# A change to a kernel

A Trainium2 kernel in Tile. Each change is traced through the code before it is run; then its result is given, and at the end why.

## The inputs

From the reference program:

~~~python
D_MODEL = 1024
BATCH = 1
SEQ = 1024
DEPTH = 1
ATT_HEADS = 16
ATT_KV_HEADS = 4
ATT_GROUP = ATT_HEADS // ATT_KV_HEADS
ATT_HEAD_DIM = 64
WINDOW = 128
DN_HEADS = 8
DN_HEAD_DIM = 128
CONV_K = 4
CHUNK = 64
D_FF = 4 * D_MODEL
ATT_Q_W = ATT_HEADS * ATT_HEAD_DIM
ATT_KV_W = ATT_KV_HEADS * ATT_HEAD_DIM
DN_W = DN_HEADS * DN_HEAD_DIM
IN_SPLITS = (ATT_Q_W, ATT_KV_W, ATT_KV_W, DN_W, DN_W, DN_W, DN_W, DN_HEADS, DN_HEADS, D_MODEL, D_MODEL)
D_IN = ATT_Q_W + 2 * ATT_KV_W + 4 * DN_W + 2 * DN_HEADS + 2 * D_MODEL
ALPHA = (2 * DEPTH) ** 0.25
BETA_INIT = (8 * DEPTH) ** -0.25
LN_EPS = 1e-5
RMS_EPS = 1e-6
ADA_SCALE = 0.2
kernel_name = "hybrid_swa_sink_gdn_parallel_deepnorm_adaln"
_drawn_inputs = setup_inputs
def setup_inputs(seed: int = 0) -> dict:
    key = jax.random.key(seed)
    ks = jax.random.split(key, 24)
    nrm = jax.random.normal
    L, D = DEPTH, D_MODEL
    dt = jnp.exp(jax.random.uniform(ks[8], (L, DN_HEADS), minval=np.log(1e-3), maxval=np.log(1e-1)))
    return {
        "x": nrm(ks[0], (BATCH, SEQ, D), jnp.float32),
        "c": nrm(ks[1], (BATCH, D), jnp.float32),
        "w_ada": nrm(ks[2], (L, D, 6 * D), jnp.float32) * (ADA_SCALE * D ** -0.5),
        "b_ada": nrm(ks[3], (L, 6 * D), jnp.float32) * 0.01,
        "w_in": nrm(ks[4], (L, D, D_IN), jnp.float32) * D ** -0.5,
        "conv_w": nrm(ks[5], (L, CONV_K, 3 * DN_W), jnp.float32) * CONV_K ** -0.5,
        "a_log": jnp.log(jax.random.uniform(ks[6], (L, DN_HEADS), minval=1.0, maxval=16.0)),
        "dt_bias": dt + jnp.log(-jnp.expm1(-dt)),
        "sinks": nrm(ks[7], (L, ATT_HEADS), jnp.float32),
        "dn_norm_w": 1.0 + 0.02 * nrm(ks[9], (L, DN_HEAD_DIM), jnp.float32),
        "w_oa": nrm(ks[10], (L, ATT_Q_W, D), jnp.float32) * ATT_Q_W ** -0.5,
        "w_ob": nrm(ks[11], (L, DN_W, D), jnp.float32) * DN_W ** -0.5,
        "w_out": nrm(ks[12], (L, D, D), jnp.float32) * (BETA_INIT * D ** -0.5),
        "ln1_g": 1.0 + 0.02 * nrm(ks[13], (L, D), jnp.float32),
        "ln1_b": 0.02 * nrm(ks[14], (L, D), jnp.float32),
        "w_ff1": nrm(ks[15], (L, D, D_FF), jnp.float32) * D ** -0.5,
        "b_ff1": 0.02 * nrm(ks[16], (L, D_FF), jnp.float32),
        "w_ff2": nrm(ks[17], (L, D_FF, D), jnp.float32) * (BETA_INIT * D_FF ** -0.5),
        "b_ff2": 0.02 * nrm(ks[18], (L, D), jnp.float32),
        "ln2_g": 1.0 + 0.02 * nrm(ks[19], (L, D), jnp.float32),
        "ln2_b": 0.02 * nrm(ks[20], (L, D), jnp.float32),
    }
def setup_inputs(seed=0):
    import zlib
    import numpy as np
    out = dict(_drawn_inputs(seed))
    spreads = {}
    factors = {'b_ada': 4.918,
     'sinks': 200.0,
     'dn_norm_w': 24.949,
     'ln1_b': 2.77,
     'b_ff1': 4.669,
     'b_ff2': 4.067,
     'ln2_g': 22.849,
     'ln2_b': 23.695,
     'w_oa': 4.531,
     'ln1_g': 2.677}
    for name, (base, spread) in spreads.items():
        noise = np.random.default_rng([zlib.crc32(name.encode()), seed]).standard_normal(out[name].shape)
        drawn = base * np.exp(spread * noise) if base else spread * noise
        out[name] = __import__('jax').numpy.asarray(drawn.astype(out[name].dtype))
    for name, factor in factors.items():
        out[name] = (out[name] * factor).astype(out[name].dtype)
    return out
~~~

## The kernel

This version passes the check below. Parts that the changes do not touch are left out, as marked.

~~~python
import heapq
from contextlib import ExitStack
import concourse.bass as bass
import concourse.tile as tile
from concourse import mybir
from concourse._compat import with_exitstack
from concourse.masks import make_identity
F32 = mybir.dt.float32
F32R = mybir.dt.float32r
BF16 = mybir.dt.bfloat16
AF = mybir.ActivationFunctionType
ALU = mybir.AluOpType
AX = mybir.AxisListType
PSUM = bass.MemoryType.PSUM
DRAM = bass.MemoryType.DRAM
P = 128
D = 1024
S = 1024
KT = D // P
NT = S // P
HALF = 512
D_FF = 4096
ALPHA = 2.0 ** 0.25
LN_EPS = 1e-5
RMS_EPS = 1e-6
NEG = -1e30
C_QA, C_KA, C_VA, C_DQ, C_DK, C_DV, C_Z, C_B, C_GA, C_GB = (
    0, 1024, 1280, 1536, 2560, 3584, 4608, 5632, 5648, 6672)
@with_exitstack
def hybrid_layer_kernel(ctx: ExitStack, tc: tile.TileContext,
# ... lines 31 to 40 left out
    V, A, G, T = nc.vector, nc.scalar, nc.gpsimd, nc.tensor
    const = ctx.enter_context(tc.tile_pool(name="const", bufs=1))
    wp = ctx.enter_context(tc.tile_pool(name="wp", bufs=4))
    big = ctx.enter_context(tc.tile_pool(name="big", bufs=1))
    ps = ctx.enter_context(tc.tile_pool(name="ps", bufs=2, space=PSUM))
    dram = ctx.enter_context(tc.tile_pool(name="dram", bufs=1, space=DRAM))
    def psum(tag, bufs, name=None):
        return ps.tile([P, HALF], F32, tag=tag, bufs=bufs, name=name or tag)
    def mm_tile():
        return psum("mm", 3)
    def bc(ap, shape):
        return ap.to_broadcast(shape)
    attn_d = dram.tile([KT, P, S], F32, name="attn_d")
    ta_d = dram.tile([KT, P, S], F32, name="ta_d")
    ga_d = dram.tile([KT, P, S], F32, name="ga_d")
    gb_d = dram.tile([KT, P, S], F32, name="gb_d")
    og_d = dram.tile([KT, P, S], F32, name="og_d")
    kt_d = dram.tile([8, P, S], F32, name="kt_d")
    kd_d = dram.tile([8, P, S], F32, name="kd_d")
    e_d = dram.tile([8, P, S], F32, name="e_d")
    re_d = dram.tile([8, P, S], F32, name="re_d")
    md_d = dram.tile([8, 2, NT, 64, 64], F32, name="md_d")
    l21_d = dram.tile([8, 64, NT, 64], F32, name="l21_d")
    tt_d = dram.tile([8, 2, NT, 64, 64], F32, name="tt_d")
    t_d = dram.tile([8, 2, NT, 64, 64], F32, name="t_d")
    r_d = dram.tile([NT, P, D], F32, name="r_d")
    gt_d = dram.tile([2, D], F32, name="gt_d")
    res_d = dram.tile([NT, P, D], F32, name="res_d")
    ident = const.tile([P, P], F32, name="ident")
    make_identity(nc, ident)
    ones = const.tile([P, P], F32, name="ones")
    V.memset(ones, 1.0)
    tri = const.tile([P, P], F32, name="tri")
    G.affine_select(out=tri, in_=ones, pattern=[[1, P]], compare_op=ALU.is_ge, fill=0.0,
                    base=0, channel_multiplier=-1)
    sgt = const.tile([P, P], F32, name="sgt")
    G.affine_select(out=sgt, in_=ones, pattern=[[-1, P]], compare_op=ALU.is_gt, fill=0.0,
                    base=0, channel_multiplier=1)
    amask = const.tile([P, 2 * P], F32, name="amask")
# ... lines 80 to 84 left out
    eps_ln = const.tile([P, 1], F32, name="eps_ln")
    V.memset(eps_ln, LN_EPS)
    eps_rms = const.tile([P, 1], F32, name="eps_rms")
    V.memset(eps_rms, RMS_EPS)
    eps_q = const.tile([P, 1], F32, name="eps_q")
    V.memset(eps_q, RMS_EPS * P * RMS_EPS)
    c_col = const.tile([P, KT], F32, name="c_col")
    nc.sync.dma_start(out=c_col, in_=c.rearrange("(k p) -> p k", p=P))
    rows_a = wp.tile([P, P], F32, tag="wl", name="rows_a")
    rows_b = wp.tile([P, P], F32, tag="wl", name="rows_b")
# ... lines 95 to 97 left out
    for src, n in ((b_ada, 48), (ln1_g, KT), (ln1_b, KT), (b_ff1, D_FF // P), (dn_norm_w, 1)):
# ... lines 99 to 101 left out
    cols = const.tile([P, P], F32, name="cols")
    convc = const.tile([P, P], F32, name="convc")
    for dst, src in ((cols, rows_a), (convc, rows_b)):
        t = psum("a", 2)
        T.transpose(t[:, 0:P], src, ident)
        V.tensor_copy(out=dst, in_=t[:, 0:P])
# ... lines 108 to 110 left out
    sinkc = const.tile([P, 16], F32, name="sinkc")
    nc.gpsimd.dma_start(out=sinkc, in_=sinks[None, :].partition_broadcast(P))
    dtb = const.tile([P, 8], F32, name="dtb")
    nc.gpsimd.dma_start(out=dtb, in_=dt_bias[None, :].partition_broadcast(P))
    alog = const.tile([P, 8], F32, name="alog")
    nc.gpsimd.dma_start(out=alog, in_=a_log[None, :].partition_broadcast(P))
    A.activation(out=c_col, in_=c_col, func=AF.Silu)
    def split(hi, lo, src):
        A.activation(out=hi, in_=src, func=AF.Copy)
        V.tensor_tensor(out=lo, in0=src, in1=hi.bitcast(F32), op=ALU.subtract)
    def load_raw(src, shape, spare):
        raw = wp.tile(shape, F32, tag="wr", name="wr", bufs=2)
        nc.sync.dma_start(out=raw, in_=src)
        return raw, shape, spare
    def parts_of(raw, shape, spare):
        if spare is None:
            return wp.tile(shape, F32R, tag="wh", name="wh"), wp.tile(shape, F32R, tag="wl", name="wl")
        return (big2.tile(shape, F32R, tag=f"h{spare}", name="swh"),
                big2.tile(shape, F32R, tag=f"l{spare}", name="swl"))
    def in_cols(w, col):
        return (w[:, col:col + P].rearrange("(k p) c -> p k c", p=P), [P, KT, P], None)
    Q = 256
    CH, NL = 2, 6
    NF = D_FF // P
    NC = (NF - NL) // CH
# ... lines 136 to 157 left out
    def ff2_rows(f, spare=None):
        return (w_ff2[f * P:(f + 1) * P, :], [P, D], spare)
# ... lines 160 to 167 left out
    AHEAD = 2
    def next_w(n=1):
        while len(ready) < n + AHEAD and (raws or wseq):
            if not raws:
                if wseq[0][2] is not None and len(ready) >= n:
                    break
                raws.append(load_raw(*wseq.pop(0)))
            r = raws.pop(0)
            hi, lo = parts_of(*r)
            split(hi, lo, r[0])
            ready.append((hi, lo))
        return [ready.pop(0) for _ in range(n)]
    def fm_unit(xh, xl):
        wh, wl = next_w()[0]
        res = []
        for half in range(2):
            sl = slice(half * HALF, (half + 1) * HALF)
            t = mm_tile()
            for k in range(KT):
                T.matmul(t, lhsT=wh[:, k, :], rhs=xh[k][:, sl], start=k == 0, stop=False)
                T.matmul(t, lhsT=wh[:, k, :], rhs=xl[k][:, sl], start=False, stop=False)
                T.matmul(t, lhsT=wl[:, k, :], rhs=xh[k][:, sl], start=False, stop=k == KT - 1)
            res.append(t)
        return res
    halves = [slice(0, HALF), slice(HALF, 2 * HALF)]
    events, count, order = [], [0], [0]
    def at(p, f, *args):
        order[0] += 1
        heapq.heappush(events, (p, order[0], f, args))
    def after(n, f, *args):
        at(count[0] + n, f, *args)
    def run_events(p):
        while events and events[0][0] <= p:
            _, _, f, args = heapq.heappop(events)
            f(*args)
    def drain_events():
        while events:
            count[0] = max(count[0], events[0][0])
            run_events(count[0])
    def stream_w():
        while len(raws) < 2 and wseq:
            raws.append(load_raw(*wseq.pop(0)))
        hi, lo = ready.pop(0)
        def part(hl, raw, p):
            split(hl[0][:, p], hl[1][:, p], raw[:, p])
        def start():
            if raws:
                r = raws.pop(0)
                hl = parts_of(*r)
                ready.append(hl)
                m = r[1][1] // 2
                for i in range(2):
                    after(16 * i, part, hl, r[0], slice(m * i, m * i + m))
        after(16, start)
        return hi, lo
    def stream_unit(xh, xl, done, interleave=False):
        wh, wl = stream_w()
        ts = [None, None]
        def step(half, k):
            sl = halves[half]
            if k == 0:
                ts[half] = mm_tile()
            for m in range(3):
                w, xx = ((wh, xh), (wh, xl), (wl, xh))[m]
                run_events(count[0])
                T.matmul(ts[half], lhsT=w[:, k, :], rhs=xx[k][:, sl], start=k == 0 and m == 0,
                         stop=k == KT - 1 and m == 2)
                count[0] += 1
        if interleave:
            for k in range(KT):
                for half in range(2):
                    step(half, k)
            for half in range(2):
                after(1, done, half, ts[half])
        else:
            for half in range(2):
                for k in range(KT):
                    step(half, k)
                after(1, done, half, ts[half])
    def ada_cols(pool, dst, lo, n, tag, plus, rows):
        ts = []
        for kh in range(2):
            t = wp.tile([P, 4, n], F32, tag=tag, name="adaw")
            nc.sync.dma_start(out=t, in_=w_ada[kh * 512:(kh + 1) * 512, lo:lo + n].rearrange("(k p) c -> p k c", p=P))
            ts.append(t)
        m = n // P
        if rows:
# ... lines 255 to 257 left out
            acc = pool.tile([1, n], F32, tag="adarow", name="adarow", bufs=2)
            A.activation(out=acc, in_=t[0:1, 0:n], func=AF.Copy)
        else:
            acc = pool.tile([P, n], F32, tag="adaacc", name="adaacc", bufs=2)
# ... lines 262 to 272 left out
        V.tensor_tensor(out=dst, in0=t[:, 0:m], in1=bada[:, lo // P:lo // P + m], op=ALU.add)
        if plus:
            V.tensor_scalar(out=dst, in0=dst, scalar1=1.0, scalar2=None, op0=ALU.add)
    sh2 = const.tile([P, KT], F32, name="sh2")
    sc2 = const.tile([P, KT], F32, name="sc2")
    sh1 = const.tile([P, KT], F32, name="sh1")
    sc1 = const.tile([P, KT], F32, name="sc1")
    uh = [big.tile([P, S], F32R, tag=f"h{k}", name=f"uh{k}") for k in range(KT)]
    ul = [big.tile([P, S], F32R, tag=f"l{k}", name=f"ul{k}") for k in range(KT)]
    gp_pool = tc.tile_pool(name="gp", bufs=2, side="right")
    gpool = gp_pool.__enter__()
    vhl_pool = tc.tile_pool(name="vhl", bufs=1, side="right")
    vp = vhl_pool.__enter__()
    vhl = vp.tile([P, NT, 4, P], F32R, name="vhl")
    pv_pool = tc.tile_pool(name="pv", bufs=1, side="right")
    pv = pv_pool.__enter__()
    NV = 272
    wvh = pv.tile([P, KT, NV], F32R, name="wvh")
    wvl = pv.tile([P, KT, NV], F32R, name="wvl")
    with tc.tile_pool(name="p0", bufs=1, side="right") as p0:
        wz = p0.tile([P, HALF], BF16, name="wz")
# ... lines 294 to 298 left out
        for kh in range(2):
            wv = p0.tile([P, 4, NV], F32, tag=f"wv{kh}", name="wv")
# ... lines 301 to 310 left out
        for t2 in range(NT // 2):
            tok2 = slice(2 * t2 * P, (2 * t2 + 2) * P)
            xts = []
            for i in range(2):
                xt = p0.tile([P, D], F32, tag="xin", name="xin", bufs=4)
                nc.sync.dma_start(out=xt, in_=x[(2 * t2 + i) * P:(2 * t2 + i + 1) * P, :])
                xts.append(xt)
            for q in range(4):
# ... lines 319 to 323 left out
                for j in range(2):
                    k = 2 * q + j
                    src = tp[:, 2 * j * P:(2 * j + 2) * P]
                    tm = p0.tile([P, 2 * P], F32, tag="utm", name="utm", bufs=4)
# ... lines 328 to 335 left out
    def small(name):
        return const.tile([P, NT, 8], F32, name=name)
# ... lines 338 to 340 left out
    def flat(t):
        return t.rearrange("p n h -> p (n h)")
    with tc.tile_pool(name="pa", bufs=2, side="right") as pa:
        if True:
            ba = pv.tile([P, NT, 16], F32, name="ba")
# ... lines 346 to 357 left out
            def tmp(name):
                return pv.tile([P, NT, 8], F32, name=name)
            A.activation(out=beta, in_=ba[:, :, 0:8], func=AF.Sigmoid)
            xs, y, r, z2, pl = (tmp(n) for n in ("xs", "y", "r", "z2", "pl"))
            ea = pv.tile([P, 8], F32, name="ea")
# ... lines 363 to 389 left out
            sel = pv.tile([64, 8, P], F32R, name="sel")
            selc = pv.tile([64, 8], F32, name="selc")
            V.tensor_tensor(out=selc, in0=ident[0:64, 0:8], in1=ident[0:64, 32:40], op=ALU.add)
            V.tensor_copy(out=sel, in_=bc(selc[:, :, None], [64, 8, P]))
            gT = pv.tile([64, S], F32R, name="gT")
            zer = pv.tile([64, 1], F32, name="zer")
# ... lines 396 to 404 left out
            def decays(h):
                re = pa.tile([P, S], F32, tag="re", name="re", bufs=1)
                e = pa.tile([P, S], F32, tag="e", name="e")
                dl = pa.tile([P, NT, P], F32, tag="dl", name="dl", bufs=1)
# ... lines 409 to 424 left out
        def conv(pool, pst, wi, dst, bufs):
            pad = pool.tile([P, S + 4], F32, tag="pad", name="pad", bufs=bufs)
            V.memset(pad[:, 0:3], 0.0)
            for half in range(2):
                A.activation(out=pad[:, 3 + half * HALF:3 + (half + 1) * HALF], in_=pst[half], func=AF.Copy)
                A.activation(out=dst[:, halves[half]], in_=pst[half], func=AF.Copy, scale=convw[:, 3, wi:wi + 1])
            for j in (2, 1, 0):
                V.scalar_tensor_tensor(out=dst, in0=pad[:, j:j + S], scalar=convw[:, j, wi:wi + 1], in1=dst,
                                       op0=ALU.mult, op1=ALU.add)
            A.activation(out=dst, in_=dst, func=AF.Silu)
        for h in range(8):
            kT = pa.tile([P, S], F32, tag="kT", name="kT")
# ... lines 437 to 439 left out
            junk = pa.tile([P, P], F32, tag="junk", name="junk")
# ... lines 441 to 455 left out
            kd = pa.tile([P, S], F32, tag="kd", name="kd", bufs=1)
            mt = pa.tile([P, NT, P], F32, tag="mt", name="mt", bufs=1)
            for half in range(2):
                V.tensor_tensor(out=kd[:, halves[half]].rearrange("p (n c) -> p n c", n=4),
                                in0=tps[half].rearrange("p (n c) -> p n c", n=4),
                                in1=bc(kdc[:, 4 * half:4 * half + 4, h:h + 1], [P, 4, P]), op=ALU.mult)
# ... lines 462 to 473 left out
            for b in range(2):
                r = slice(64 * b, 64 * b + 64)
                nc.gpsimd.dma_start(out=md_d[h, b].rearrange("n s c -> s n c"), in_=mt[r, :, r])
            nc.gpsimd.dma_start(out=l21_d[h], in_=mt[0:64, :, 64:128])
# ... lines 478 to 482 left out
    psol_pool = tc.tile_pool(name="psol", bufs=1)
    so = psol_pool.__enter__()
    pb_pool = tc.tile_pool(name="pb", bufs=2, side="right")
    pb = pb_pool.__enter__()
    M = so.tile([P, 64, 64], F32, name="M")
    Mf = M.rearrange("p s c -> p (s c)")
    nc.gpsimd.dma_start(out=Mf, in_=md_d.rearrange("h b n s c -> (h b n) (s c)"))
    def solve_init():
        V.memset(Mf[:, 0:4096:65], 1.0)
    def solve_step(s):
        w = 63 - s
        t = so.tile([P, 1024], F32, tag="st", name="stt", bufs=1)
        tv = t[:, 0:s * w].rearrange("p (a b) -> p a b", a=s)
        V.tensor_tensor(out=tv, in0=bc(M[:, 0:s, s:s + 1], [P, s, w]),
                        in1=bc(M[:, s:s + 1, s + 1:64], [P, s, w]), op=ALU.mult)
        V.tensor_tensor(out=M[:, 0:s, s + 1:64], in0=M[:, 0:s, s + 1:64], in1=tv, op=ALU.add)
    def solve_store():
        nc.gpsimd.dma_start(out=tt_d.rearrange("h b n s c -> (h b n) (s c)"), in_=Mf)
    def solve_store_t(q):
        t = so.tile([P, 16, 64], F32, tag="st", name="tc", bufs=1)
        V.tensor_copy(out=t, in_=M[:, :, 16 * q:16 * q + 16].rearrange("p s c -> p c s"))
        nc.gpsimd.dma_start(out=t_d.rearrange("h b n c s -> (h b n) (c s)")[:, q * 1024:(q + 1) * 1024],
                            in_=t.rearrange("p c s -> p (c s)"))
    SOL0, SOL1 = 60, 1130
    cost = [s * (63 - s) + 80 for s in range(1, 63)]
    at(SOL0, solve_init)
    acc_c = 0
    for s in range(1, 63):
        at(SOL0 + (SOL1 - SOL0) * acc_c // sum(cost), solve_step, s)
        acc_c += cost[s - 1]
    at(SOL1, solve_store)
    for q in range(4):
        at(SOL1 + 6 + 8 * q, solve_store_t, q)
    kks, qss, kraw = {}, {}, {}
    def k_done(u):
        t = pb.tile([P, S], F32, tag="ks", name="ks", bufs=1)
        kraw[u] = t
        def done(half, pt):
            A.activation(out=t[:, halves[half]], in_=pt, func=AF.Copy)
        return done
    def k_parts(u, i):
        t = kraw[u]
        hh = pb.tile([P, S], F32R, tag=f"khh{i}", name="khh", bufs=1)
        ll = pb.tile([P, S], F32R, tag=f"kll{i}", name="kll", bufs=1)
        r = slice(64 * i, 64 * i + 64)
        o = slice(64 - 64 * i, 128 - 64 * i)
        def part(sl):
            A.activation(out=hh[r, sl], in_=t[r, sl], func=AF.Copy)
            V.tensor_tensor(out=ll[r, sl], in0=t[r, sl], in1=hh[r, sl].bitcast(F32), op=ALU.subtract)
            A.activation(out=hh[o, sl], in_=t[r, sl], func=AF.Copy)
            V.tensor_copy(out=ll[o, sl], in_=ll[r, sl].bitcast(F32))
        for half in range(2):
            after(7 * half, part, halves[half])
        kks[2 * u + i] = (hh, ll)
    def q_done(j):
        qs = [pb.tile([P, S], F32R, tag=f"qs{i}", name="qs") for i in range(2)]
        qss[j] = qs
        def done(half, pt):
            sl = halves[half]
            for i in range(2):
                r = slice(64 * i, 64 * i + 64)
                o = slice(64 - 64 * i, 128 - 64 * i)
                A.activation(out=qs[i][r, sl], in_=pt[r], func=AF.Copy, scale=0.125)
                V.scalar_tensor_tensor(out=qs[i][o, sl], in0=pt[r], scalar=0.125,
                                       in1=qs[i][r, sl].bitcast(F32), op0=ALU.mult, op1=ALU.subtract)
        return done
    def gate_done(i):
        t = gpool.tile([P, S], F32, tag="gate", name="gate")
        def done(half, pt):
            A.activation(out=t[:, halves[half]], in_=pt, func=AF.Copy)
            if half == 1:
                nc.sync.dma_start(out=(ga_d if i < KT else gb_d)[i % KT], in_=t)
        return done
    att = {}
    def att_scores(s):
        j, n = s // 8, s % 8
        hh, ll = kks[j // 2]
        qs = qss[j]
        lo = max(n - 1, 0) * P
        W = (n + 1) * P - lo
        mo = 2 * P - W
        sc = psum("a", 2)
        sm = pb.tile([P, 2, 2 * P], F32, tag="sm", name="sm")
        st = pb.tile([P, 12], F32, tag="stat", name="stat")
        for i in range(2):
            o = sc[:, i * 2 * P:i * 2 * P + W]
            T.matmul(o, lhsT=qs[i][:, n * P:(n + 1) * P], rhs=hh[:, lo:lo + W], start=True, stop=False)
            T.matmul(o, lhsT=qs[i][:, n * P:(n + 1) * P], rhs=ll[:, lo:lo + W], start=False, stop=True)
        def top():
            for i in range(2):
                V.tensor_tensor_reduce(out=sm[:, i, 0:W], in0=sc[:, i * 2 * P:i * 2 * P + W],
                                       in1=amask[:, mo:mo + W], scale=1.0,
                                       scalar=sinkc[:, 2 * j + i:2 * j + i + 1], op0=ALU.add, op1=ALU.max,
                                       accum_out=st[:, i:i + 1])
            V.tensor_scalar(out=st[:, 2:4], in0=st[:, 0:2], scalar1=-1.0, scalar2=None, op0=ALU.mult)
            V.tensor_tensor(out=st[:, 4:6], in0=sinkc[:, 2 * j:2 * j + 2], in1=st[:, 0:2], op=ALU.subtract)
        def expo():
            for i in range(2):
                A.activation(out=sm[:, i, 0:W], in_=sm[:, i, 0:W], func=AF.Exp, bias=st[:, 2 + i:3 + i],
                             accum_out=st[:, 6 + i:7 + i])
            A.activation(out=st[:, 4:6], in_=st[:, 4:6], func=AF.Exp)
        def inv():
            V.tensor_tensor(out=st[:, 8:10], in0=st[:, 6:8], in1=st[:, 4:6], op=ALU.add)
            V.reciprocal(out=st[:, 10:12], in_=st[:, 8:10])
        def scale():
            for i in range(2):
                A.activation(out=sm[:, i, 0:W], in_=sm[:, i, 0:W], func=AF.Copy, scale=st[:, 10 + i:11 + i])
        after(5, top)
        after(12, expo)
        after(19, inv)
        after(22, scale)
        att[s] = sm, W // P
    def att_turn(s):
        sm, nb = att.pop(s)
        tp = psum("b", 2)
        for b in range(nb):
            for i in range(2):
                T.transpose(tp[:, (2 * b + i) * P:(2 * b + i + 1) * P], sm[:, i, b * P:(b + 1) * P], ident)
        F = nb * 2 * P
        ph = pb.tile([P, HALF], F32R, tag="ph", name="ph")
        pl_ = pb.tile([P, HALF], F32R, tag="pl", name="pl")
        def parts():
            A.activation(out=ph[:, 0:F], in_=tp[:, 0:F], func=AF.Copy)
            after(6, low)
        def low():
            V.tensor_tensor(out=pl_[:, 0:F], in0=tp[:, 0:F], in1=ph[:, 0:F].bitcast(F32), op=ALU.subtract)
        after(6, parts)
        att[s] = ph, pl_, nb
    def att_values(s):
# ... lines 612 to 618 left out
        bot = pb.tile([64, 256], F32, tag="bot", name="bot")
        def top():
            A.activation(out=bot, in_=av[64:128, 0:256], func=AF.Copy)
            after(4, join)
        def join():
            if n % 2 == 0:
                att["at"] = pb.tile([P, 2 * P], F32, tag="at", name="at")
            o = att["at"]
            for i in range(2):
                V.tensor_tensor(out=o[64 * i:64 * i + 64, (n % 2) * P:(n % 2 + 1) * P],
                                in0=av[0:64, i * P:(i + 1) * P], in1=bot[:, i * P:(i + 1) * P], op=ALU.add)
            if n % 2 == 1:
                nc.gpsimd.dma_start(out=attn_d[j, :, (n - 1) * P:(n + 1) * P], in_=o)
        after(5, top)
    def slot(s):
        return SLOT0 + SLOT * s
# ... lines 635 to 646 left out
    pce_pool = tc.tile_pool(name="pce", bufs=1)
# ... lines 648 to 650 left out
    def open_pc():
        nonlocal pc, pc_pool
        pb_pool.__exit__(None, None, None)
        vhl_pool.__exit__(None, None, None)
        pc_pool = tc.tile_pool(name="pc", bufs=2, side="right")
        pc = pc_pool.__enter__()
        for i in range(2):
            TTs.append(pc.tile([P, NT, P], F32, name=f"TT{i}", bufs=1))
            V.memset(TTs[i][64:128, :, 0:64], 0.0)
    OPEN = slot(63) + VAL + 15
    at(OPEN, open_pc)
    def big4(tag, dtype=F32, shape=None, bufs=2):
        return pc.tile(shape or [P, S], dtype, tag=tag, name=tag, bufs=bufs)
    def conv_done(pool, wi, dst):
        pads = []
        def done(half, pt):
            sl = halves[half]
            if half == 0:
                pads.append(pool.tile([P, S + 4], F32, tag="pad", name="pad", bufs=1))
                V.memset(pads[0][:, 0:3], 0.0)
            pad = pads[0]
            A.activation(out=pad[:, 3 + half * HALF:3 + (half + 1) * HALF], in_=pt, func=AF.Copy)
            A.activation(out=dst[:, sl], in_=pt, func=AF.Copy, scale=convw[:, 3, wi:wi + 1])
            def tap(j):
                V.scalar_tensor_tensor(out=dst[:, sl], in0=pad[:, j + half * HALF:j + (half + 1) * HALF],
                                       scalar=convw[:, j, wi:wi + 1], in1=dst[:, sl], op0=ALU.mult, op1=ALU.add)
            for j in range(3):
                after(4 + 3 * j, tap, 2 - j)
            after(13, lambda: A.activation(out=dst[:, sl], in_=dst[:, sl], func=AF.Silu))
        return done
    heads = [dict() for _ in range(8)]
    def chunk(n):
        return slice(n * P, (n + 1) * P)
    def hd_load(h):
        d = heads[h]
        d["kT"], d["kd"], d["E"], d["Re"] = big4("kT"), big4("kd"), big4("E"), big4("Re", bufs=1)
        TT = d["TT"] = TTs[h % 2]
# ... lines 688 to 697 left out
        for t, src in (("kT", kt_d), ("E", e_d), ("Re", re_d), ("kd", kd_d)):
            nc.sync.dma_start(out=d[t], in_=src[h])
        d["ssq"] = pc.tile([P, NT], F32, tag="ssq", name="ssq")
        d["sso"] = pc.tile([P, NT], F32, tag="sso", name="sso")
        d["vr"], d["o"] = big4("vr"), big4("o")
    def hd_z(h):
        d = heads[h]
        Z = d["Z"] = big4("Z", shape=[P, 4, 64], bufs=1)
        zp = psum("b", 2)
        for n in range(NT):
            r, o = slice(64 * (n % 2), 64 * (n % 2) + 64), slice(64 - 64 * (n % 2), 128 - 64 * (n % 2))
            m = n // 2
            T.matmul(zp[o, m * 64:(m + 1) * 64], lhsT=d["L21"][r, m, :], rhs=d["T1"][r, m, :], start=True, stop=True)
        after(2, lambda: A.activation(out=Z.rearrange("p n s -> p (n s)"), in_=zp[:, 0:256], func=AF.Copy))
    def hd_x(h):
        d = heads[h]
        TT, Z = d["TT"], d["Z"]
# ... lines 715 to 720 left out
        def put():
            for i in range(2):
                A.activation(out=TT[0:64, i::2, 64:128],
                             in_=xp[64 * i:64 * i + 64, 0:256].rearrange("p (n c) -> p n c", n=4), func=AF.Copy)
        after(2, put)
    def junk():
        return pc.tile([P, P], F32, tag="junk", name="junk")
    def hd_qturn(h, half):
        d = heads[h]
        tp = psum("b", 2)
        for j in range(4):
            T.transpose(tp[:, chunk(j)], d["qT"][:, chunk(4 * half + j)], ident)
        def sq(j):
            n = 4 * half + j
            A.activation(out=junk(), in_=tp[:, chunk(j)], func=AF.Square, accum_out=d["ssq"][:, n:n + 1])
        for j in range(4):
            after(2 + j, sq, j)
    def hd_kq(h, half):
        d = heads[h]
        kq = psum("b", 2)
        for j in range(4):
            cs = chunk(4 * half + j)
            T.matmul(kq[:, chunk(j)], lhsT=d["kT"][:, cs], rhs=d["qT"][:, cs], start=True, stop=True)
        def low(j):
            n = 4 * half + j
            V.scalar_tensor_tensor(out=d["E"][:, chunk(n)], in0=kq[:, chunk(j)], scalar=rk[:, n, h:h + 1],
                                   in1=d["E"][:, chunk(n)], op0=ALU.mult, op1=ALU.mult)
        def dec():
            sl = halves[half]
            V.tensor_tensor(out=d["qT"][:, sl], in0=d["qT"][:, sl], in1=d["Re"][:, sl], op=ALU.mult)
# ... lines 751 to 753 left out
    def hd_vturn(h, half):
        d = heads[h]
        tp = psum("b", 2)
        for j in range(4):
            T.transpose(tp[:, chunk(j)], d["vT"][:, chunk(4 * half + j)], ident)
        def put(j):
            n = 4 * half + j
            V.tensor_scalar(out=d["vr"][:, chunk(n)], in0=tp[:, chunk(j)], scalar1=irk[:, n, h:h + 1], scalar2=None,
                            op0=ALU.mult)
        for j in range(4):
            after(2 + j, put, j)
    def hd_a(h, n):
        d = heads[h]
        if n:
            kS = psum("a", 2)
            T.matmul(kS[:, 0:P], lhsT=d["kT"][:, chunk(n)], rhs=d["St"], start=True, stop=True)
            rhs = d["rhs"] = pc.tile([P, P], F32, tag="rhs", name="rhs")
            after(1, lambda: V.scalar_tensor_tensor(out=rhs, in0=kS[:, 0:P], scalar=negegc[:, n, h:h + 1],
                                                    in1=d["vr"][:, chunk(n)], op0=ALU.mult, op1=ALU.add))
        else:
            d["rhs"] = d["vr"][:, chunk(0)]
    def hd_b(h, n):
        d = heads[h]
        Wp = psum("a", 2)
        T.matmul(Wp[:, 0:P], lhsT=d["TT"][:, n, :], rhs=d["rhs"], start=True, stop=True)
        vn = d["vn"] = pc.tile([P, P], F32, tag="vn", name="vn")
        after(1, lambda: A.activation(out=vn, in_=Wp[:, 0:P], func=AF.Copy, scale=brk[:, n, h:h + 1]))
    def hd_c(h, n):
# ... lines 782 to 784 left out
        if n < NT - 1:
            sp = psum("a", 2)
            T.matmul(sp[:, 0:P], lhsT=d["kd"][:, cs], rhs=vn, start=True, stop=True)
            S2 = d["St"] = pc.tile([P, P], F32, tag="St", name="St")
            def state():
                if n:
                    V.scalar_tensor_tensor(out=S2, in0=S1, scalar=last[:, n, h:h + 1], in1=sp[:, 0:P],
                                           op0=ALU.mult, op1=ALU.add)
                else:
                    V.tensor_copy(out=S2, in_=sp[:, 0:P])
# ... lines 795 to 799 left out
        def put():
            A.activation(out=junk(), in_=op_[:, 0:P], func=AF.Square, accum_out=d["sso"][:, n:n + 1])
            V.tensor_copy(out=d["o"][:, cs], in_=op_[:, 0:P])
        after(4, put)
    def hd_norm(h):
        d = heads[h]
        fs = pc.tile([P, NT], F32, tag="fs", name="fs")
        V.tensor_scalar(out=fs, in0=d["ssq"], scalar1=RMS_EPS * P * P, scalar2=None, op0=ALU.mult)
        V.tensor_tensor(out=fs, in0=fs, in1=d["sso"], op=ALU.add)
        A.activation(out=fs, in_=fs, func=AF.Sqrt, scale=1.0 / P, bias=eps_q)
        def sc(n):
            if n == 0:
                V.reciprocal(out=fs, in_=fs)
            V.tensor_scalar(out=d["o"][:, chunk(n)], in0=d["o"][:, chunk(n)], scalar1=fs[:, n:n + 1], scalar2=None,
                            op0=ALU.mult)
        for n in range(NT):
            after(11 + n, sc, n)
    def hd_out(h, half):
        d = heads[h]
        tp = psum("b", 2)
        for j in range(4):
            T.transpose(tp[:, chunk(j)], d["o"][:, chunk(4 * half + j)], ident)
        def put():
            V.scalar_tensor_tensor(out=d["sz"][:, halves[half]], in0=tp, scalar=normw, in1=d["sz"][:, halves[half]],
                                   op0=ALU.mult, op1=ALU.mult)
            if half == 1:
                nc.gpsimd.dma_start(out=og_d[h], in_=d["sz"])
        after(2, put)
    def sz_done(h):
        def done(half, pt):
            if half == 0:
                heads[h]["sz"] = big4("sz")
            A.activation(out=heads[h]["sz"][:, halves[half]], in_=pt, func=AF.Silu)
        return done
    HOP = 6
    for h in range(8):
        b = Q0 + 144 * h
        at(max(b, OPEN + 1), hd_load, h)
        for half in range(2):
# ... lines 839 to 843 left out
        R = b + 140
# ... lines 845 to 850 left out
        at(R + 3 * HOP * NT + 24, hd_out, h, 1)
    ah, al, araw = [None] * KT, [None] * KT, [None] * KT
    def attn_load(k):
        ga, re = (gpool, "gate", 2), (pc, "Re", 1)
        pool, tag, n = (ga, ga, re, (pce, "pad", 1), (pce, "vT", 1), ga, ga, re)[k]
        araw[k] = pool.tile([P, S], F32, tag=tag, name="ar", bufs=n)
        nc.sync.dma_start(out=araw[k], in_=attn_d[k])
    def attn_split(k):
        ah[k] = big.tile([P, S], F32R, tag=f"h{k}", name="ah")
        al[k] = big.tile([P, S], F32R, tag=f"l{k}", name="al")
        for half in range(2):
            split(ah[k][:, halves[half]], al[k][:, halves[half]], araw[k][:, halves[half]])
    for h in range(8):
        heads[h]["qT"] = pce.tile([P, S], F32, tag="qT", name="qT", bufs=2)
        stream_unit(uh, ul, conv_done(pce, h, heads[h]["qT"]))
        heads[h]["vT"] = pce.tile([P, S], F32, tag="vT", name="vT")
# ... lines 867 to 873 left out
    def ada_load(f, kq):
        lo = (2, 5, 3, 4)[f // 2] * D + (f % 2) * HALF
        w2 = p2.tile([P, 2, HALF], F32, tag="adaq", name="adaq", bufs=3)
        nc.sync.dma_start(out=w2, in_=w_ada[kq * 256:(kq + 1) * 256, lo:lo + HALF]
                          .rearrange("(k p) c -> p k c", p=P))
        if kq == 0:
            accs[f] = p2.tile([P, HALF], F32, tag="adaacc", name="adaacc", bufs=3)
        for j in range(2):
            after(18 + 4 * j, ada_add, accs[f], w2[:, j, :], 2 * kq + j)
        if kq == 3:
            after(30, ada_part, f, accs[f])
    def ada_add(acc, w, k):
        if k == 0:
            V.tensor_scalar(out=acc, in0=w, scalar1=c_col[:, 0:1], scalar2=None, op0=ALU.mult)
        else:
            V.scalar_tensor_tensor(out=acc, in0=w, scalar=c_col[:, k:k + 1], in1=acc, op0=ALU.mult, op1=ALU.add)
    def ada_part(f, acc):
        sec, half = (2, 5, 3, 4)[f // 2], f % 2
        lo = sec * D + half * HALF
        t = psum("a", 2)
        if sec in (2, 5):
            b = p2.tile([1, HALF], F32, tag="adab", name="adab", bufs=1)
            nc.gpsimd.dma_start(out=b, in_=b_ada[None, lo:lo + HALF])
            T.matmul(t[0:1, :], lhsT=ones[:, 0:1], rhs=acc, start=True, stop=True)
            V.scalar_tensor_tensor(out=b, in0=t[0:1, :], scalar=1.0, in1=b, op0=ALU.add, op1=ALU.add)
            nc.gpsimd.dma_start(out=gt_d[f // 2:f // 2 + 1, halves[half]], in_=b)
        else:
            dst = (sh2 if sec == 3 else sc2)[:, 4 * half:4 * half + 4]
            for j in range(4):
                T.matmul(t[:, j:j + 1], lhsT=acc[:, j * P:(j + 1) * P], rhs=ones[:, 0:1], start=True, stop=True)
            V.tensor_tensor(out=dst, in0=t[:, 0:4], in1=bada[:, lo // P:lo // P + 4], op=ALU.add)
            if sec == 4:
                V.tensor_scalar(out=dst, in0=dst, scalar1=1.0, scalar2=None, op0=ALU.add)
# ... lines 907 to 910 left out
    def ya_done(f):
        t = gpool.tile([P, S], F32, tag="gate", name="ga")
        nc.gpsimd.dma_start(out=t, in_=ga_d[f])
        after(20, lambda: A.activation(out=t, in_=t, func=AF.Sigmoid))
        def done(half, pt):
            V.tensor_tensor(out=t[:, halves[half]], in0=pt, in1=t[:, halves[half]], op=ALU.mult)
            if half == 1:
                nc.gpsimd.dma_start(out=ta_d[f], in_=t)
        return done
    YA = Q0 + 48 * 24
    CLOSE = R + 3 * HOP * NT + 30
    oh, ol = [None] * KT, [None] * KT
    def og_load(k):
        raw = p2.tile([P, S], F32, tag="adaq", name="or", bufs=3)
        nc.sync.dma_start(out=raw, in_=og_d[k])
        oh[k] = big2.tile([P, S], F32R, tag=f"h{k}", name=f"oh{k}")
        ol[k] = big2.tile([P, S], F32R, tag=f"l{k}", name=f"ol{k}")
        for half in range(2):
            after(18 + 4 * half, lambda s: split(oh[k][:, s], ol[k][:, s], raw[:, s]), halves[half])
    def open_p2():
        nonlocal big2, p2, p2_pool
        pc_pool.__exit__(None, None, None)
        pce_pool.__exit__(None, None, None)
        big2 = ctx.enter_context(tc.tile_pool(name="big2", bufs=1))
        p2_pool = tc.tile_pool(name="p2", bufs=2, side="right")
        p2 = p2_pool.__enter__()
        uses = []
        for i in range(32):
            if i < KT:
                uses.append((og_load, i))
            uses.append((ada_load, i // 4, i % 4))
        for i, u in enumerate(uses):
            after(2 + 13 * i, *u)
    big2 = p2 = p2_pool = None
    at(CLOSE, open_p2)
    for f in range(KT):
        stream_unit(ah, al, ya_done(f), interleave=f == 0)
    mh, ml = [None] * KT, [None] * KT
    def yb_done(f):
        sg = gpool.tile([P, S], F32, tag="gate", name="sg")
        nc.gpsimd.dma_start(out=sg, in_=gb_d[f])
        after(16, lambda: A.activation(out=sg, in_=sg, func=AF.Sigmoid))
        ta = p2.tile([P, S], F32, tag="ta", name="ta", bufs=1)
        nc.gpsimd.dma_start(out=ta, in_=ta_d[f])
        mh[f] = big.tile([P, S], F32R, tag=f"h{f}", name="mh")
        ml[f] = big.tile([P, S], F32R, tag=f"l{f}", name="ml")
        def done(half, pt):
            sl = halves[half]
            V.tensor_tensor(out=sg[:, sl], in0=pt, in1=sg[:, sl], op=ALU.mult)
            V.tensor_tensor(out=sg[:, sl], in0=sg[:, sl], in1=ta[:, sl], op=ALU.add)
            split(mh[f][:, sl], ml[f][:, sl], sg[:, sl])
        return done
    for f in range(KT):
        stream_unit(oh, ol, yb_done(f))
    drain_events()
    manual.__exit__(None, None, None)
    p2_pool.__exit__(None, None, None)
    gp_pool.__exit__(None, None, None)
    def stats(r, st):
        for half in range(2):
            V.bn_stats(out=st[:, 6 * half:6 * half + 6], in_=r[:, halves[half]])
        V.bn_aggr(out=st[:, 12:14], in_=st[:, 0:12])
        A.activation(out=st[:, 14:15], in_=st[:, 13:14], func=AF.Sqrt, bias=eps_ln)
        V.reciprocal(out=st[:, 15:16], in_=st[:, 14:15])
    def row(dst, src):
        nc.gpsimd.dma_start(out=dst, in_=src[None, :].partition_broadcast(P))
    u2h = [big2.tile([P, S], F32R, tag=f"h{k}", name=f"u2h{k}") for k in range(KT)]
    u2l = [big2.tile([P, S], F32R, tag=f"l{k}", name=f"u2l{k}") for k in range(KT)]
    with tc.tile_pool(name="pe", bufs=2, side="right") as pe:
        gt1 = pe.tile([P, D], F32, name="gt1", bufs=1)
        row(gt1, gt_d[0])
        rs = []
        for q in range(4):
            qs_ = slice(q * Q, (q + 1) * Q)
            wt = next_w(2)
            for t in range(NT):
                tok = slice(t * P, (t + 1) * P)
                xq = pe.tile([P, Q], F32, tag="xq", name="xq", bufs=4)
                nc.sync.dma_start(out=xq, in_=x[tok, qs_])
                pt = mm_tile()
                for k in range(KT):
                    wh, wl = wt[k // 4]
                    T.matmul(pt[:, 0:Q], lhsT=mh[k][:, tok], rhs=wh[:, k % 4, :], start=k == 0, stop=False)
                    T.matmul(pt[:, 0:Q], lhsT=mh[k][:, tok], rhs=wl[:, k % 4, :], start=False, stop=False)
                    T.matmul(pt[:, 0:Q], lhsT=ml[k][:, tok], rhs=wh[:, k % 4, :], start=False, stop=k == KT - 1)
                if q < 3:
                    r = pe.tile([P, Q], F32, tag="rq", name="rq")
                    rq = r
                else:
                    r = pe.tile([P, D], F32, tag="r", name="r", bufs=4)
# ... lines 1001 to 1007 left out
                st = pe.tile([P, 16], F32, tag="st", name="st")
                stats(r, st)
                V.tensor_scalar(out=r, in0=r, scalar1=st[:, 12:13], scalar2=st[:, 15:16],
                                op0=ALU.subtract, op1=ALU.mult)
                nc.gpsimd.dma_start(out=res_d[t], in_=r)
                rs.append(r)
# ... lines 1014 to 1016 left out
                for kp in range(4):
# ... lines 1018 to 1023 left out
                    for j in range(2):
                        k = 2 * kp + j
                        src = tp[:, 2 * j * P:(2 * j + 2) * P]
                        tm = pe.tile([P, 2 * P], F32, tag="tm", name="tm", bufs=2)
# ... lines 1028 to 1032 left out
    with tc.tile_pool(name="pf", bufs=2, side="right") as pf:
        acc = [big.tile([P, D], F32, tag=f"h{t}", name="acc") for t in range(NT)]
        def ff1(f):
            pst = fm_unit(u2h, u2l)
            hh = pf.tile([P, S], F32R, tag="hh", name="hh", bufs=6)
            hl = big.tile([P, S], F32R, tag=f"l{f % 6}", name="hl")
            for half in range(2):
                sl = halves[half]
                t = pf.tile([P, HALF], F32, tag="ft", name="ft")
                A.activation(out=t, in_=pst[half], func=AF.Relu, bias=bf1[:, f:f + 1])
                A.activation(out=hh[:, sl], in_=t, func=AF.Square)
                V.tensor_tensor(out=t, in0=t, in1=t, op=ALU.mult)
                V.tensor_tensor(out=hl[:, sl], in0=t, in1=hh[:, sl].bitcast(F32), op=ALU.subtract)
            return hh, hl
        def ff2(fs, hs, first=False, last=False):
            ws = next_w(len(fs))
            n = len(fs)
            for t in range(NT):
                tok = slice(t * P, (t + 1) * P)
                pts = []
                for half in range(2):
# ... lines 1054 to 1066 left out
                    else:
                        tm = pf.tile([P, HALF], F32, tag="ft", name="fe")
                        V.tensor_tensor(out=tm, in0=pt, in1=gt2[:, sl], op=ALU.mult)
                        V.tensor_tensor(out=a, in0=a, in1=tm, op=ALU.add)
                if last:
                    r = acc[t]
                    st = pf.tile([P, 16], F32, tag="st", name="st")
# ... lines 1074 to 1082 left out
        G2 = big.tile([P, D], F32, tag="l6", name="G2")
        B2 = big.tile([P, D], F32, tag="l7", name="B2")
        row(G2, gt_d[1])
        row(B2, b_ff2)
        V.tensor_tensor(out=G2, in0=G2, in1=B2, op=ALU.mult)
        row(B2, ln1_b)
        V.scalar_tensor_tensor(out=B2, in0=B2, scalar=ALPHA, in1=G2, op0=ALU.mult, op1=ALU.add)
        row(G2, ln1_g)
        V.tensor_scalar(out=G2, in0=G2, scalar1=ALPHA, scalar2=None, op0=ALU.mult)
        def residual(t):
            r = pf.tile([P, D], F32, tag="hh", name="rr", bufs=6)
            nc.gpsimd.dma_start(out=r, in_=res_d[t])
            V.tensor_tensor(out=r, in0=r, in1=G2, op=ALU.mult)
            V.tensor_tensor(out=r, in0=r, in1=B2, op=ALU.add)
            nc.gpsimd.dma_start(out=res_d[t], in_=r)
# ... lines 1098 to 1107 left out
        gt2 = big.tile([P, D], F32, tag="l6", name="gt2")
        row(gt2, gt_d[1])
        for t in range(NT):
            res = big.tile([P, D], F32, tag="l7", name="res")
# ... lines 1112 to 1114 left out
        g2row = big2.tile([P, D], F32, tag="h0", name="g2row")
        b2row = big2.tile([P, D], F32, tag="h1", name="b2row")
# ... lines 1117 to 1120 left out
_INS = ["x", "c", "w_ada", "b_ada", "w_in", "conv_w", "a_log", "dt_bias", "sinks", "dn_norm_w",
        "w_oa", "w_ob", "w_out", "ln1_g", "ln1_b", "w_ff1", "b_ff1", "w_ff2", "b_ff2", "ln2_g", "ln2_b"]
_OUTS = [((1, 1024, 1024), "float32")]
def kernel(**inputs):
# ... lines 1125 to 1131 left out
    for name in _INS:
        a = _np.ascontiguousarray(inputs[name])
        arrays[f"in_{name}_dram"] = a
        args.append(nc.dram_tensor(f"in_{name}_dram", a.shape, _mybir.dt.from_np(a.dtype), kind="ExternalInput").ap())
    for i, (shape, dtype) in enumerate(_OUTS):
        dt = _mybir.dt.from_np(_np.dtype(dtype))
        args.append(nc.dram_tensor(f"out_{i}_dram", shape, dt, kind="ExternalOutput").ap())
# ... lines 1139 to 1144 left out
~~~

## The check

Each version is built for the chip and then run in the instruction-level simulator with its race detector on. The run must end, and the outputs must be finite and agree with the reference within bounds. A version can fail by a data race, a semaphore race, a deadlock, NaN or inf, wrong values, a read of memory that it has not written, or a refusal by the build. The simulator fills memory that was never written with NaN and refuses most reads of bytes that still belong to an earlier tile. Tile gives a tile its slot at its first write; tiles of one tag take their slots in the order in which the code first writes them, while other ready work may be reordered; a deadlock over slots is found when the kernel is built.

## Change 1, to the kernel above

~~~diff
--- before.py
+++ after.py
@@ -204,12 +204,15 @@
         while events:
             count[0] = max(count[0], events[0][0])
             run_events(count[0])
+    def split_s(hi, lo, src, lag=6):
+        A.activation(out=hi, in_=src, func=AF.Copy)
+        after(lag, lambda: V.tensor_tensor(out=lo, in0=src, in1=hi.bitcast(F32), op=ALU.subtract))
     def stream_w():
         while len(raws) < 2 and wseq:
             raws.append(load_raw(*wseq.pop(0)))
         hi, lo = ready.pop(0)
         def part(hl, raw, p):
-            split(hl[0][:, p], hl[1][:, p], raw[:, p])
+            split_s(hl[0][:, p], hl[1][:, p], raw[:, p])
         def start():
             if raws:
                 r = raws.pop(0)
@@ -489,13 +492,16 @@
     nc.gpsimd.dma_start(out=Mf, in_=md_d.rearrange("h b n s c -> (h b n) (s c)"))
     def solve_init():
         V.memset(Mf[:, 0:4096:65], 1.0)
+    steps = {}
     def solve_step(s):
         w = 63 - s
         t = so.tile([P, 1024], F32, tag="st", name="stt", bufs=1)
         tv = t[:, 0:s * w].rearrange("p (a b) -> p a b", a=s)
         V.tensor_tensor(out=tv, in0=bc(M[:, 0:s, s:s + 1], [P, s, w]),
                         in1=bc(M[:, s:s + 1, s + 1:64], [P, s, w]), op=ALU.mult)
-        V.tensor_tensor(out=M[:, 0:s, s + 1:64], in0=M[:, 0:s, s + 1:64], in1=tv, op=ALU.add)
+        steps[s] = tv
+    def solve_add(s):
+        V.tensor_tensor(out=M[:, 0:s, s + 1:64], in0=M[:, 0:s, s + 1:64], in1=steps.pop(s), op=ALU.add)
     def solve_store():
         nc.gpsimd.dma_start(out=tt_d.rearrange("h b n s c -> (h b n) (s c)"), in_=Mf)
     def solve_store_t(q):
@@ -508,8 +514,9 @@
     at(SOL0, solve_init)
     acc_c = 0
     for s in range(1, 63):
-        at(SOL0 + (SOL1 - SOL0) * acc_c // sum(cost), solve_step, s)
-        acc_c += cost[s - 1]
+        for f in (solve_step, solve_add):
+            at(SOL0 + (SOL1 - SOL0) * acc_c // (2 * sum(cost)), f, s)
+            acc_c += cost[s - 1]
     at(SOL1, solve_store)
     for q in range(4):
         at(SOL1 + 6 + 8 * q, solve_store_t, q)
@@ -528,8 +535,10 @@
         o = slice(64 - 64 * i, 128 - 64 * i)
         def part(sl):
             A.activation(out=hh[r, sl], in_=t[r, sl], func=AF.Copy)
+            A.activation(out=hh[o, sl], in_=t[r, sl], func=AF.Copy)
+            after(6, low, sl)
+        def low(sl):
             V.tensor_tensor(out=ll[r, sl], in0=t[r, sl], in1=hh[r, sl].bitcast(F32), op=ALU.subtract)
-            A.activation(out=hh[o, sl], in_=t[r, sl], func=AF.Copy)
             V.tensor_copy(out=ll[o, sl], in_=ll[r, sl].bitcast(F32))
         for half in range(2):
             after(7 * half, part, halves[half])
@@ -538,13 +547,15 @@
         qs = [pb.tile([P, S], F32R, tag=f"qs{i}", name="qs") for i in range(2)]
         qss[j] = qs
         def done(half, pt):
-            sl = halves[half]
             for i in range(2):
                 r = slice(64 * i, 64 * i + 64)
-                o = slice(64 - 64 * i, 128 - 64 * i)
-                A.activation(out=qs[i][r, sl], in_=pt[r], func=AF.Copy, scale=0.125)
-                V.scalar_tensor_tensor(out=qs[i][o, sl], in0=pt[r], scalar=0.125,
-                                       in1=qs[i][r, sl].bitcast(F32), op0=ALU.mult, op1=ALU.subtract)
+                A.activation(out=qs[i][r, halves[half]], in_=pt[r], func=AF.Copy, scale=0.125)
+                after(5 + 3 * i, low, i, halves[half], pt)
+        def low(i, sl, pt):
+            r = slice(64 * i, 64 * i + 64)
+            o = slice(64 - 64 * i, 128 - 64 * i)
+            V.scalar_tensor_tensor(out=qs[i][o, sl], in0=pt[r], scalar=0.125,
+                                   in1=qs[i][r, sl].bitcast(F32), op0=ALU.mult, op1=ALU.subtract)
         return done
     def gate_done(i):
         t = gpool.tile([P, S], F32, tag="gate", name="gate")
@@ -859,7 +870,7 @@
         ah[k] = big.tile([P, S], F32R, tag=f"h{k}", name="ah")
         al[k] = big.tile([P, S], F32R, tag=f"l{k}", name="al")
         for half in range(2):
-            split(ah[k][:, halves[half]], al[k][:, halves[half]], araw[k][:, halves[half]])
+            split_s(ah[k][:, halves[half]], al[k][:, halves[half]], araw[k][:, halves[half]], 3)
     for h in range(8):
         heads[h]["qT"] = pce.tile([P, S], F32, tag="qT", name="qT", bufs=2)
         stream_unit(uh, ul, conv_done(pce, h, heads[h]["qT"]))
@@ -926,7 +937,7 @@
         oh[k] = big2.tile([P, S], F32R, tag=f"h{k}", name=f"oh{k}")
         ol[k] = big2.tile([P, S], F32R, tag=f"l{k}", name=f"ol{k}")
         for half in range(2):
-            after(18 + 4 * half, lambda s: split(oh[k][:, s], ol[k][:, s], raw[:, s]), halves[half])
+            after(18 + 4 * half, lambda s: split_s(oh[k][:, s], ol[k][:, s], raw[:, s]), halves[half])
     def open_p2():
         nonlocal big2, p2, p2_pool
         pc_pool.__exit__(None, None, None)
@@ -958,7 +969,7 @@
             sl = halves[half]
             V.tensor_tensor(out=sg[:, sl], in0=pt, in1=sg[:, sl], op=ALU.mult)
             V.tensor_tensor(out=sg[:, sl], in0=sg[:, sl], in1=ta[:, sl], op=ALU.add)
-            split(mh[f][:, sl], ml[f][:, sl], sg[:, sl])
+            after(7, split_s, mh[f][:, sl], ml[f][:, sl], sg[:, sl])
         return done
     for f in range(KT):
         stream_unit(oh, ol, yb_done(f))
~~~

### Trace

1. Hunks, in order.
- `split_s`: ScalarE copy now, the VectorE subtract queued `lag` matmuls later.
- `stream_w.part`: `split_s` on tags `wh`/`wl`/`wr`.
- Solve: multiply and add become two events, sharing `st` (1 buffer) and the dict `steps`.
- Event times of the solve: divisor `2 * sum(cost)`.
- `k_parts`: both copies into `hh`, then `low` 6 later into `ll`.
- `q_done`: the other half of `qs[i]` is written by `low`, 5 or 8 later, from `pt` (PSUM tag `mm`).
- `attn_split`: `split_s` with lag 3 (`ah`, `al`, `araw`).
- `og_load`: `split_s` with lag 6 (`oh`, `ol`, `adaq`).
- `yb_done`: `split_s` queued 7 later (`mh`, `ml`, `gate`).

2. `split_s` stands after `after`, and `src`, `hi`, `lo` are its own parameters, so each lambda holds its own values. The operands are those of `split`: one F32 SBUF source and the bitcast `hi`. Dependencies come from the order in which instructions are issued by the Python code. The danger is therefore one kind: does any reader get issued before its delayed writer? Each place is taken with that question.

3. `stream_w`. A unit is 2 * 8 * 3 = 48 matmuls, and `run_events(count[0])` runs before each. Take the unit start as 0. `start` fires at 16; `part` for i=0 is pushed at 16 and popped in the same loop, since `run_events` retests the heap. Its subtract runs at 22. For i=1 the copy is at 32 and the subtract at 38. An older pair is still ahead of it in `ready`, so that pair is popped at 96. Is `raw` reloaded earlier? `load_raw` is called by the next `stream_w`, at 48, after 38. First trip, middle trip and last have the same arithmetic. `wl` is now first written at 22 rather than 16, and the order among `wl` tiles is unchanged. After the last unit `drain_events()` precedes `next_w`, and its loop also runs events pushed while draining. Closed.

4. Solve. Does any add miss its own multiply? For s=1, cost = 62 + 80 = 142: the step is at 60 + 0, and the add at 60 + 1070 * 142 // (2 * sum). The times never decrease and ties go by `order[0]`, so the sequence is step 1, add 1, step 2, add 2, up to step 62, add 62. In a middle trip, s=31, `t` holds 31 * 32 = 992 of 1024 elements, and `steps.pop(31)` is that view. `st` has one buffer, and tile s+1 is first written after add s, so the slot is free. The last add has `acc_c = 2 * sum - 142`, hence time below or at 1130; should it round to SOL1, it was still pushed before `solve_store`. `solve_init` was pushed first at 60. Nothing else among the printed lines writes `M` between a step and its add. The loop variable `f` is newly set here at kernel scope, but the functions using `f` take it as a parameter or, like `run_events`, set it themselves, and the later loops set it again. Closed.

5. `k_parts`. `hh[r]` and `hh[o]` are written at 0 and 7, `low` at 6 and 13 after the call. `low` reads `hh[r, sl]`, written by `part` with the same `sl`, and `t[r, sl]`. The `ll[o]` copy reads `ll[r]`, written just above it. `low` is defined after `part` but before any event runs. `ks` has one buffer: a next K unit that begins at the call writes its first half no earlier than 25, and 13 is before that. The reader is `att_scores`, which needs `ll`. Its start, `SLOT0`, is set in lines 478 to 482, and the calls of `k_parts` lie in lines 635 to 646, all left out. The last write moves from 7 to 13. The first attention slot also needs a Q projection of 48 matmuls, but its place relative to the K parts is not printed, so the gap cannot be summed. This remains open, with no printed line showing a failure.

6. `q_done`. `done` runs 1 after its half. The `low` events come 5 and 8 later, so 6 and 9 after the half. Arguments `i`, `halves[half]`, `pt` are passed by value, so i is not captured late. Is `pt` overwritten by then? `mm` has 3 buffers; a half ending at 24 has its buffer asked for again at 72, and `low` reads at 33. The VectorE instruction has one PSUM tensor and one SBUF tensor, within the one-PSUM-input limit that the Trainium skill's PSUM page states. Rows `r` and `o` together cover all 128 rows read by `att_scores`. The whole tile is ready at 9 after the unit, against 1 before. Whether slot 8j falls in those 8 matmuls depends on the same hidden lines. Open as in step 5.

7. `attn_split`, lag 3. The calls are in lines 867 to 873, left out. The first reader is `stream_unit(ah, al, ya_done(f), interleave=f == 0)`. There `al[k]` is first read at 6k + 1: 1, 25 and 43 for k = 0, 4, 7. If the preceding unit is not interleaved, `uh[k]` is last read in it at 24 + 3k + 2, so a split can come from 27 + 3k on; with lag 3 the low parts then land at 30 for k=0 and 51 for k=7, against reads at 49 and 91 on that scale. There is room for a sensible schedule, though the printed lines do not fix it. `araw` slots shared by k=0 and k=5, or k=2 and k=7, only make a load wait for the subtract, which waits for no later load. `pc` closes at CLOSE = Q0 + 1148 + 144 + 30 = Q0 + 1322, against YA = Q0 + 1152, so the delay of 3 does not cross it unless the unseen calls are very late.

8. `og_load`. Use 2k is `og_load(k)`, at CLOSE + 2 + 26k. For k=0: copies at Q0 + 1342 and 1346, subtracts at 1348 and 1352. For k=4: load at 1428, last subtract 1456. For k=7: load at 1506, copies 1524 and 1528, subtracts 1530 and 1534. The `oh` units start after 24 + 8 units, at Q0 + 1536, taking Q0 as the count at the first head unit, as `YA` implies. 1534 is before 1536, and k=7 is not read until 21 matmuls later. `adaq` has three buffers and a use every 13, so a slot returns at 39, after 28. Closed.

9. `yb_done`. `done` for half 1 is at 1 into the next unit, the `hi` copy at 8, the subtract at 14. The arguments of `after` are evaluated in `done`, and `sg` is final there before `split_s` reads it. `gate` has two buffers, so `sg` of f+2 is first written at 48, after 14. `mh[f]` reuses the slot of `ah[f]`, whose last reader was issued in the last `ya` unit. For f=7 the events run in `drain_events()`, nested ones too, ahead of `p2_pool` and `gp_pool` closing and of the first read of `mh`. Closed.

10. Weighing. No tile grows and no new kind of operand appears. All delays that can be summed end before their readers, the tightest being 1534 against 1536. The riskiest accesses are `al[k]` at lag 3, and `ll` and `qs` before `att_scores`; their call times are hidden. If one failed, it would be a read of unwritten rows. The shorter lag of 3 suits a place with less slack, and the forecast is a pass.

Verdict before the run: it passes the check (chance of passing: 80 in 100).

### Result

The version passed the check.

## Why change 1 passed

A near version deadlocked:

~~~text
DeadlockException: Deadlock detected!
Tile wr_2247 (needed by I-2248, InstDMACopy from kernel.py::123) is waiting for a slot of tag 'wr' (without tag= or offset=, a tile's tag is its name) of pool 'wp' (bufs=2); all of that tag's slots are held by wr_2083, wr_2144.
Tile stt_2174 (needed by I-2175, InstTensorTensor from kernel.py::499) is waiting for a slot of tag 'st' of pool 'psol' (bufs=1); all of that tag's slots are held by stt_2169.
If the tiles on a line above must be live at the same time, raise bufs= for their tag or give some of them another tag.
  line 1146, in kernel: with _tile.TileContext(nc) as tc:
~~~

From that version to this one:

~~~diff
--- before.py
+++ after.py
@@ -493,4 +493,5 @@
     def solve_init():
         V.memset(Mf[:, 0:4096:65], 1.0)
+    steps = {}
     def solve_step(s):
         w = 63 - s
@@ -499,5 +500,7 @@
         V.tensor_tensor(out=tv, in0=bc(M[:, 0:s, s:s + 1], [P, s, w]),
                         in1=bc(M[:, s:s + 1, s + 1:64], [P, s, w]), op=ALU.mult)
-        after(3, lambda: V.tensor_tensor(out=M[:, 0:s, s + 1:64], in0=M[:, 0:s, s + 1:64], in1=tv, op=ALU.add))
+        steps[s] = tv
+    def solve_add(s):
+        V.tensor_tensor(out=M[:, 0:s, s + 1:64], in0=M[:, 0:s, s + 1:64], in1=steps.pop(s), op=ALU.add)
     def solve_store():
         nc.gpsimd.dma_start(out=tt_d.rearrange("h b n s c -> (h b n) (s c)"), in_=Mf)
@@ -512,6 +515,7 @@
     acc_c = 0
     for s in range(1, 63):
-        at(SOL0 + (SOL1 - SOL0) * acc_c // sum(cost), solve_step, s)
-        acc_c += cost[s - 1]
+        for f in (solve_step, solve_add):
+            at(SOL0 + (SOL1 - SOL0) * acc_c // (2 * sum(cost)), f, s)
+            acc_c += cost[s - 1]
     at(SOL1, solve_store)
     for q in range(4):
~~~

The riskiest place is the split of the solve. Tag `st` has one buffer and now lives from `solve_step` to a later `solve_add`. `for f in (solve_step, solve_add)` pushes both before the events run, with non-decreasing times and ties broken by `order[0]`. So add s is always issued before multiply s+1. The sum of `cost` is 46624: multiply 1 falls at 60, add 1 at 61, multiply 2 at 63.

The near version queued the add with `after(3, ...)` when the step ran. Step 1 at 60 put add 1 at 63, and step 2 also stood at 60 + 1070 * 142 // 46624 = 63, pushed earlier, so it came out first. Multiply 2 then needed the only `st` slot, and the reader that frees it came later in the code. That add writes `M[:, 0:1, 2:64]`, which overlaps the `M[:, 0:2, 2:3]` that multiply 2 reads, so it also waits for multiply 2: a cycle.

The message prints `stt_2174` waiting on `stt_2169`. That these are s=2 and s=1 is likely; it names no s. The `wr` line is likely a consequence: splits behind the stalled VectorE work never free `wr_2083` and `wr_2144`. The slot rule comes from the message; the cycle from the code.

The trace in hindsight. The forecast was right. Step 4 decided it: step 1, add 1, step 2, add 2, with the one-buffer slot free at each multiply; its costs and order recount correctly.

Step 2 is too narrow: "The danger is therefore one kind". A tile whose slot is still held by an unissued reader is a second kind, as the near run's `st` line shows; steps 3 to 9 did test slots. Step 10's "the tightest being 1534 against 1536" sets a write against the start of a unit, not against its reader: by step 8's own count k=7 is first read 21 matmuls after 1536, so the 38 against 48 of step 3, where the `wr` slot is loaded again, is tighter.

Steps 5, 6 and 7 rested on left-out call times. The pass settles for the simulator that `ll`, `qs` and `al` are written in time; the chip was not run.

To carry over. When a tile's last reader is moved into a later event and, like add 1 here, would wait for the first write of the next tile of the same one-buffer tag if issued after it, check that it is issued before that write, including ties in event time, where the event pushed first runs first.
